# A change to a kernel

A Trainium2 kernel in raw Bass. Each change is traced through the code before it is run; then its result is given, and at the end why.

## The inputs

From the reference program:

~~~python
D_MODEL = 2048
BATCH = 1
SEQ = 256
DEPTH = 1
DEC_BATCH = 8
DEC_SEQ = 1
PAST_LEN = 256
PAGE_SIZE = 128
N_META = 16
SB_HEADS = 16
SB_HEAD_DIM = 64
D_ATTN = SB_HEADS * SB_HEAD_DIM
SB_SCALE = SB_HEAD_DIM ** -0.5
SB_BIAS_INIT = -7.0
Q_BLOCK = 128
D_CONV = D_MODEL // 2
CONV_WIDTH = 31
PEER_HEADS = 8
PEER_N_KEYS = 128
PEER_N_EXPERTS = PEER_N_KEYS * PEER_N_KEYS
PEER_QUERY_DIM = 256
PEER_HALF = PEER_QUERY_DIM // 2
PEER_TOPK = 16
PEER_TOKEN_CHUNK = 128
IN_COLS = 3 * D_ATTN + 2 * D_CONV + 2 * D_MODEL
SPLITS = (D_ATTN, 2 * D_ATTN, 3 * D_ATTN, 3 * D_ATTN + 2 * D_CONV, 3 * D_ATTN + 2 * D_CONV + D_MODEL)
RMS_EPS = 1e-6
LN_EPS = 1e-5
kernel_name = "hybrid_stickbreak_conformer_peer_step"
_drawn_inputs = setup_inputs
def setup_inputs(seed: int = 0) -> dict:
    key = jax.random.key(seed)
    ks = jax.random.split(key, 24)
    n_pages = PAST_LEN // PAGE_SIZE
    n_used = DEC_BATCH * n_pages
    n_pool = n_used + (n_used + 3) // 4
    f32 = jnp.float32
    def nrm(k, shape, scale):
        return jax.random.normal(k, shape, f32) * scale
    page_table = jax.random.permutation(ks[0], n_pool)[:n_used].reshape(DEC_BATCH, n_pages).astype(jnp.int32)
    return {
        'x_prompt': nrm(ks[1], (BATCH, SEQ, D_MODEL), 1.0),
        'x_sample': nrm(ks[2], (DEC_BATCH, DEC_SEQ, D_MODEL), 1.0),
        'cache_k': nrm(ks[3], (DEPTH, n_pool, PAGE_SIZE, SB_HEADS, SB_HEAD_DIM), 1.0),
        'cache_v': nrm(ks[4], (DEPTH, n_pool, PAGE_SIZE, SB_HEADS, SB_HEAD_DIM), 1.0),
        'state_conv': nrm(ks[5], (DEPTH, DEC_BATCH, CONV_WIDTH - 1, D_CONV), 0.5),
        'page_table': page_table,
        'meta_tokens': nrm(ks[6], (N_META, D_MODEL), 1.0),
        'norm_mix_g': 1.0 + nrm(ks[7], (DEPTH, D_MODEL), 0.02),
        'w_in': nrm(ks[8], (DEPTH, D_MODEL, IN_COLS), D_MODEL ** -0.5),
        'sb_bias': SB_BIAS_INIT + nrm(ks[22], (DEPTH, SB_HEADS), 0.1),
        'w_dw': nrm(ks[9], (DEPTH, CONV_WIDTH, D_CONV), CONV_WIDTH ** -0.5),
        'b_dw': nrm(ks[10], (DEPTH, D_CONV), 0.02),
        'conv_ln_g': 1.0 + nrm(ks[11], (DEPTH, D_CONV), 0.02),
        'conv_ln_b': nrm(ks[12], (DEPTH, D_CONV), 0.02),
        'w_branch_attn': nrm(ks[13], (DEPTH, D_ATTN, D_MODEL), D_ATTN ** -0.5),
        'w_branch_conv': nrm(ks[14], (DEPTH, D_CONV, D_MODEL), D_CONV ** -0.5),
        'w_out': nrm(ks[15], (DEPTH, D_MODEL, D_MODEL), D_MODEL ** -0.5),
        'norm_ffn_g': 1.0 + nrm(ks[16], (DEPTH, D_MODEL), 0.02),
        'w_query': nrm(ks[17], (DEPTH, D_MODEL, PEER_HEADS * PEER_QUERY_DIM), D_MODEL ** -0.5),
        'sub_keys': nrm(ks[18], (DEPTH, 2, PEER_N_KEYS, PEER_HALF), PEER_HALF ** -0.5),
        'expert_u': nrm(ks[19], (DEPTH, PEER_N_EXPERTS, D_MODEL), D_MODEL ** -0.5),
        'expert_v': nrm(ks[20], (DEPTH, PEER_N_EXPERTS, D_MODEL), 0.5 * PEER_HEADS ** -0.5),
        'norm_final_g': 1.0 + nrm(ks[21], (D_MODEL,), 0.02),
    }
def setup_inputs(seed=0):
    import zlib
    import numpy as np
    out = dict(_drawn_inputs(seed))
    spreads = {}
    factors = {'cache_k': 3.058,
     'cache_v': 2.873,
     'sb_bias': 8.0,
     'b_dw': 3.749,
     'conv_ln_g': 4.952,
     'conv_ln_b': 5.439,
     'w_branch_attn': 2.854,
     'norm_ffn_g': 4.301,
     'norm_final_g': 2.759}
    for name, (base, spread) in spreads.items():
        noise = np.random.default_rng([zlib.crc32(name.encode()), seed]).standard_normal(out[name].shape)
        drawn = base * np.exp(spread * noise) if base else spread * noise
        out[name] = __import__('jax').numpy.asarray(drawn.astype(out[name].dtype))
    for name, factor in factors.items():
        out[name] = (out[name] * factor).astype(out[name].dtype)
    return out
~~~

## The kernel

This version passes the check below. Parts that the changes do not touch are left out, as marked.

~~~python
from contextlib import ExitStack
import concourse.bass as bass
from concourse import mybir
F32 = mybir.dt.float32
F32R = mybir.dt.float32r
U32 = mybir.dt.uint32
I32 = mybir.dt.int32
ACT = mybir.ActivationFunctionType
ALU = mybir.AluOpType
AX_X = mybir.AxisListType.X
P = 128
D = 2048
KD = D // P
SEQ, DEC, META = 256, 8, 16
LIVE = SEQ + DEC
NT = LIVE + META
# ... lines 17 to 26 left out
HALF = 8
QT = HALF // 2
RAW, SPLIT = 4, 4
AHEAD = 3
# ... lines 31 to 35 left out
PAIR_QRY = PAIR_OUT + T_QRY // 2
PAIR_U = PAIR_QRY + NK // 2
HEAD_SPLITS = 28
# ... lines 39 to 43 left out
TT, RT = 3, 2
# ... lines 45 to 54 left out
def program(nc, ctx, weights, xT, gains, u_tiles, expert_v, v_rows, cache_k, cache_v, stateT, page_table, sb_bias,
# ... lines 56 to 65 left out
    raw = place("raw", 0, [P, RAW, HALF, P])
    hi = [place(f"hi{s}", at["raw"] + 2048 * s, [P, QT, P], F32R) for s in range(SPLIT)]
    lo = [place(f"lo{s}", at["hi3"] + 2048 * s, [P, QT, P], F32R) for s in range(SPLIT)]
# ... lines 69 to 71 left out
    gain = place("gain", at["iota"], [P, 3, KD])
# ... lines 73 to 96 left out
    X = 38400
    assert early <= X
    gates = place("gates", X, [P, 2 * KD, LIVE])
    h2 = [place("h2_hi", X, [P, KD, LIVE], F32R), place("h2_lo", X + 16896, [P, KD, LIVE], F32R)]
    Y = X + 33792
    x = place("x", Y, [P, KD, NT])
# ... lines 103 to 109 left out
    Z = at["tmp"]
    h = [place("h_hi", Z, [P, KD, NT], F32R), place("h_lo", Z + 17920, [P, KD, NT], F32R)]
# ... lines 112 to 117 left out
    sqs = place("sqs", Z + 17920, [P, KD, NT])
# ... lines 119 to 157 left out
    mx = [place("mx_hi", QK + 33792, [P, KD, LIVE], F32R), place("mx_lo", QK + 50688, [P, KD, LIVE], F32R)]
# ... lines 159 to 165 left out
    raw2 = [place("raw2_hi", QK, [P, KD, LIVE], F32R), place("raw2_lo", QK + 16896, [P, KD, LIVE], F32R)]
# ... lines 167 to 202 left out
    x2 = place("x2", X, [P, KD, LIVE])
# ... lines 204 to 212 left out
    ps = ctx.enter_context(nc.psum_tensor("ps", [P, 8, 512], F32))
# ... lines 214 to 219 left out
    x2_dram = nc.dram_tensor("x2_spill", [P, KD, LIVE], F32, kind="Internal").ap()
    def sem(name):
        return ctx.enter_context(nc.semaphore(name))
    raw_in = [[sem(f"raw_in{s}_{r}") for r in range(2)] for s in range(RAW)]
# ... lines 224 to 231 left out
    def vwait(dve):
        dve.wait_ge(vec_step, steps["vec"])
    a_halves = weights
    def load_half(sp, c, s, src):
        for r in range(2):
            sp.wait_ge(hi_done, 2 * c + r + 1)
            sp.wait_ge(lo_done, 2 * c + r + 1)
            sp.dma_start(raw[:, s, QT * r:QT * r + QT].rearrange("p a b -> p (a b)"),
                         src[:, QT * P * r:QT * P * (r + 1)]).then_inc(raw_in[s][r], 16)
    def raw_quarter(k):
        return raw[:, k // 2 % RAW, QT * (k % 2):QT * (k % 2) + QT]
    def split_hi(act, q0, k):
        act.wait_ge(raw_in[k // 2 % RAW][k % 2], 2 * q0 + 16 * (k // (2 * RAW)) + 16)
        act.wait_ge(mm_done, q0 + k + 1)
        nc.scalar.copy(hi[k % SPLIT][:], raw_quarter(k)).then_inc(hi_done, 1)
    def split_lo(dve, q0, k):
        dve.wait_ge(hi_done, q0 + k + 2 * RAW + 1)
        dve.wait_ge(mm_done, q0 + k + 1)
        nc.vector.tensor_tensor(lo[k % SPLIT][:], raw_quarter(k), hi[k % SPLIT][:].bitcast(F32),
# ... lines 251 to 259 stand in the diff
        pe.wait_ge(lo_done, q0 + k + 2 * RAW + 1)
        for j in range(QT):
            m = pe.matmul(out, lo[k % SPLIT][:, j], rhs[0][:, first + j, 0:n], start=False,
                          stop=stop and j == QT - 1)
        m.then_inc(mm_done, 1)
    def pe_tile(pe, i, b, rhs, n, bank=None):
        for r in range(4):
            quarter_products(pe, 8 * i, 4 * b + r, ps[:, b if bank is None else bank, 0:n], rhs, QT * r, n,
                             r == 0, r == 3)
    def pe_pairs(pe, first, last, rhs, n):
        with pe.Fori(first, last) as i:
            for b in range(2):
                pe.wait_ge(tile_free[b], i + 1)
                pe_tile(pe, i, b, rhs, n)
    def four(split, eng, i, b):
        for k in range(4 * b + AHEAD, 4 * b + AHEAD + 4):
            split(eng, 8 * i, k)
    def act_pairs(act, first, last, even, odd):
        with act.Fori(first, last) as i:
            for b, read in ((0, even), (1, odd)):
                four(split_hi, act, i, b)
                if read:
                    tile_done(act, i, b)
# ... lines 283 to 285 left out
    CALL = (None, 0, KC, KC + KD)
    CALL_N = KD
# ... lines 288 to 300 left out
    def dve_rstd(dve, n, rt, rs, tp, nth, dim, e, at_bank=7):
        dve.wait_ge(root_ready, nth)
        vchain(nc.vector.tensor_scalar(tp[:, 0:n], ps[:, at_bank, 0:n], 1.0 / dim, eps[:, e:e + 1], ALU.mult, ALU.add))
        vchain(nc.vector.scalar_tensor_tensor(out=rs[:, 0:n], in0=rt[:, 0:n], scalar=-0.5, in1=rt[:, 0:n],
                                              op0=ALU.mult, op1=ALU.mult))
        vwait(dve)
        vchain(nc.vector.tensor_tensor(rs[:, 0:n], rs[:, 0:n], tp[:, 0:n], ALU.mult))
        vwait(dve)
        vchain(nc.vector.scalar_tensor_tensor(out=rs[:, 0:n], in0=rs[:, 0:n], scalar=1.5, in1=rt[:, 0:n],
                                              op0=ALU.add, op1=ALU.mult))
        vwait(dve)
    def norm_scaled(src, slots, s, j, g, rs, n):
        nc.vector.scalar_tensor_tensor(out=slots[:, s, 0:n], in0=src[:, j, 0:n],
                                       scalar=gain[:, g, j:j + 1] if isinstance(j, int) else gain[:, g, bass.ds(j, 1)],
                                       in1=rs[:, 0:n], op0=ALU.mult, op1=ALU.mult).then_inc(norm_ready, 1)
# ... lines 316 to 322 left out
    def pe_tile_follow(pe, i, b, rhs, n, ready, count):
        for r in range(4):
            pe.wait_ge(ready, count + QT * (r + 1))
            quarter_products(pe, 8 * i, 4 * b + r, ps[:, b, 0:n], rhs, QT * r, n, r == 0, r == 3)
    zeros_made, w_zeroed = sem("zeros_made"), sem("w_zeroed")
    x_in = [sem(f"x_in{c}") for c in range(4)]
    gain_in, vec_in, const_ready = sem("gain_in"), sem("vec_in"), sem("const_ready")
    raw_h_hi, raw_h_lo = sem("raw_h_hi"), sem("raw_h_lo")
    fill0, glu_done = sem("fill0"), sem("glu_done")
    x_sq_dve = sem("x_sq_dve")
# ... lines 333 to 380 left out
    tap_at.update({t: TAPS_DONE + n for n, t in enumerate(rest)})
    TAPS_LEFT = len(rest)
    TAPS_IN = 3 * [7, 6, 6, 4, 4, 4, 6, 7] + [8, 8, 7, 5, 4, 4, 6, 2]
    STATE_AT = [1, 4, 6, 9, 12, 14, 17, 20]
    assert sum(TAPS_IN) >= TAPS_LEFT and len(STATE_AT) == KC
    ZCOLS = [slice(0, (ZW + ZM) // 2), slice((ZW + ZM) // 2, ZW + ZM)]
    def slot(i):
        return 2 * (i % 2) + i // 2
    def main_of(t, i):
        return t[:, 256 * slot(i):256 * slot(i) + 256]
    def last_of(t, i):
        return t[:, 1024 + P * slot(i):1024 + P * slot(i) + P]
    def main_bank(i):
        return ps[:, 2 + i % 2, 256 * (i // 2):256 * (i // 2) + 256]
    def last_bank(i):
        return ps[:, 4 + 2 * (i % 2), P * (i // 2):P * (i // 2) + P]
    def taps_of(t):
        ends = [min(TAPS_LEFT, sum(TAPS_IN[:n])) for n in (t, t + 1)]
        return range(*ends)
    with nc.Block() as block:
# ... lines 401 to 415 stand in the diff
            def stream(first, last):
                with sp.Fori(first, last) as i:
                    for s in range(RAW):
                        load_half(sp, 4 * i + s, s, a_halves[4 * i + s])
            stream(1, PAIR_V + 2)
            for b in range(2):
                sp.wait_ge(tile_free[b], PAIR_V + 1)
            sp.dma_start(kvT.rearrange("(j p) t -> p j t", p=P), qkv[:, KA:3 * KA, :]).then_inc(kv_done, 16)
            stream(PAIR_V + 2, PAIR_GLU + 2)
            sp.wait_ge(conv_done, 3 * KC)
            sp.dma_start(conv_p.rearrange("(j p) t -> p j t", p=P), cv[:, :, META + SEQ:]).then_inc(kv_done, 16)
            stream(PAIR_GLU + 2, PAIR_IN - 1)
            sp.wait_ge(st_new, 1)
            sp.dma_start(conv_s.rearrange("p j b t -> p (j b t)"), st[:, 1:KC * DEC * PADC + 1]).then_inc(kv_done, 16)
            stream(PAIR_IN - 1, PAIR_IN + 1)
            sp.wait_ge(kv_done, 16 * 3)
        @block.gpsimd
        def _(pool):
            pool.sem_inc(tile_free[0], 1)
# ... lines 435 to 499 left out
            pool.wait_ge(tile_free[1], PAIR_V + 1)
            for n in range(4):
                pool.wait_ge(page_in[n], 16 * 5)
            for r in range(2):
                for odd in range(2):
                    c = 2 * META * odd + META * r
                    pool.wait_ge(bd_ready, 4 + 2 * r + odd)
                    nc.gpsimd.tensor_copy(
                        kvbd[HD * r:HD * r + HD].rearrange("p (j o) c -> p j o c", o=2)[:, :, odd, c:c + META],
                        qkv[HD * r:HD * r + HD, KA:3 * KA].rearrange("p (j o) t -> p j o t", o=2)[:, :, odd, LIVE:NT])\
                        .then_inc(bd_ready, 1)
            pool.wait_ge(bd_ready, 8)
            for n in range(NP + 4, 2 * NP):
                pool.wait_ge(page_used, n // 4 * 4)
                page(n)
            pool.wait_ge(st_free, 1)
            nc.gpsimd.tensor_copy(st[:, PADC:PADC + KC * DEC * PADC].rearrange("p (q t) -> p q t", t=PADC)[:, :, 0],
                                  stn[:].rearrange("p j b -> p (j b)")).then_inc(st_new, 1)
        @block.scalar
        def _(act):
# ... lines 520 to 535 stand in the diff
                return f
            def glu_gate(i):
                act.wait_ge(glu_done, i - PAIR_V + 1)
                nc.scalar.activation(sg[:], ps[:, 0, 0:NT], ACT.Sigmoid).then_inc(tile_free[0], 1)
            def gate_out(i, b):
                nc.scalar.copy(gates[:, 2 * (i - PAIR_GLU) + b, :], ps[:, b, 0:LIVE]).then_inc(tile_free[b], 1)
            def hi_one(t, r):
                split_hi(act, 8 * (PAIR_GLU + t // 2), 4 * (t % 2) + AHEAD + r)
            def zero_cells(m):
                act.wait_ge(zeros_made, 1)
                act.dma_start(w_dram[ZERO_N * m:ZERO_N * m + ZERO_N].rearrange("n p t -> p n t"),
                              spread(zeros[:], 1, ZERO_N)).then_inc(w_zeroed, 16)
            def out(t):
                tile_done(act, PAIR_GLU + t // 2, t % 2)
                gate_out(PAIR_GLU + t // 2, t % 2)
                if t % 2:
                    zero_cells(t // 2)
            def gate_tile(t):
                for r in range(4):
                    hi_one(t, r)
                out(t)
            def keep_z(g):
                act.wait_ge(z_ready, 2 * (g + 1))
                for i in (0, 2, 1, 3):
                    nc.scalar.activation(main_of(z, i), main_bank(i), ACT.Identity,
                                         bias=bias[:, GH * g + i:GH * g + i + 1]).then_inc(z_kept, 1)
                act.wait_ge(last_ready, 2 * (g + 1))
                for i in (0, 2, 1, 3):
                    nc.scalar.activation(last_of(z, i), last_bank(i), ACT.Identity,
                                         bias=bias[:, GH * g + i:GH * g + i + 1]).then_inc(z_kept, 1)
            def abs_z(g):
                act.wait_ge(z_masked, 3 * (g + 1))
                nc.scalar.activation(e[:], z[:], ACT.Abs).then_inc(abs_done, 1)
            def exp_z(g):
                act.wait_ge(abs_done, g + 1)
                nc.scalar.activation(e[:], e[:], ACT.Exp, scale=-1.0).then_inc(e_done, 1)
            def ln_z(g):
                act.wait_ge(e_done, g + 1)
                nc.scalar.activation(e[:], e[:], ACT.Ln, bias=1.0).then_inc(ln_done, 1)
# ... lines 575 to 588 stand in the diff
                    if j is not None:
                        norm_hi_part(act, h, work, j % 4, j, j, NT)
            act_pairs(act, PAIR_Q, PAIR_V, copy_out(0), copy_out(1))
            for i in range(PAIR_V, PAIR_GLU):
                for r in range(4):
                    split_hi(act, 8 * i, AHEAD + r)
                    if i == PAIR_SOFT and r == 3:
                        act.wait_ge(d_vec, 1)
                        nc.scalar.activation(ed[:], zd[:], ACT.Abs).then_inc(d_act, 1)
                tile_done(act, i, 0)
                glu_gate(i)
                for r in range(4):
                    split_hi(act, 8 * i, 4 + AHEAD + r)
                    if i == PAIR_SOFT and r == 0:
                        act.wait_ge(d_act, 1)
                        nc.scalar.activation(ed[:], ed[:], ACT.Exp, scale=-1.0).then_inc(d_act, 1)
                    if i == PAIR_SOFT and r == 2:
                        act.wait_ge(d_act, 2)
                        nc.scalar.activation(ed[:], ed[:], ACT.Ln, bias=1.0).then_inc(d_act, 1)
                    if i == PAIR_PAGES and r == 0:
# ... lines 609 to 653 left out
                if g == NG - 1:
                    act.wait_ge(z_ready, 2 * NG)
                    act.wait_ge(last_ready, 2 * NG)
                    act.wait_ge(zm_ready, NG)
                    act.wait_ge(o_done, 3)
                    act.wait_ge(d_vec, 3)
                    nc.scalar.copy(at_p[0][:, 0:KA // 2], attn[:, 0:KA // 2]).then_inc(at_hi, 1)
                gate_tile(t + 6)
                for r in range(4):
                    hi_one(t + 7, r)
                if g == NG - 1:
                    act.wait_ge(o_done, NG + 1)
                    nc.scalar.copy(at_p[0][:, KA // 2:KA], attn[:, KA // 2:KA]).then_inc(at_hi, 1)
                out(t + 7)
        @block.tensor
        def _(pe):
            pe.sem_inc(o_done, 1)
            pe.sem_inc(mm_done, SPLIT)
            pe.wait_ge(fill0, 3)
# ... lines 673 to 680 stand in the diff
                    pe.wait_ge(x_sum, 3)
                    for j in range(QT):
                        m = pe.matmul(ps[:, 7, 0:NT], ones[:], sqs[:, j, :], start=j == 0, stop=j == QT - 1)
                    m.then_inc(sum_ready, 1)
            pe_tile(pe, 1, 1, h2, LIVE, 3)
            pe_pairs(pe, 2, PAIR_Q, h2, LIVE)
            pe.wait_ge(tile_free[0], PAIR_Q + 1)
            pe_tile_follow(pe, PAIR_Q, 0, h, NT, norm_lo, 0)
            pe.wait_ge(tile_free[1], PAIR_Q + 1)
            pe.wait_ge(const_ready, 10 + KC)
            for j in range(KA):
                m = pe.transpose(ps[0:DEC, 2 + j // 4, P * (j % 4):P * (j % 4) + P], qkv[:, j, SEQ:LIVE], ident[:])
            m.then_inc(q_tr, 1)
            pe_tile(pe, PAIR_Q, 1, h, NT)
            pe_pairs(pe, PAIR_Q + 1, PAIR_V, h, NT)
            def gate_tile(t):
                pe.wait_ge(tile_free[t % 2], PAIR_GLU + t // 2 + 1)
                pe_tile(pe, PAIR_GLU + t // 2, t % 2, h, LIVE)
            def head(g, i):
# ... lines 700 to 729 left out
            def suffix_sums(g):
                parts = sp_hi, sp_lo
                pe.wait_ge(sp_parts, 3 * (g + 1))
                for b in range(2):
                    o = ps[:, 2 + b, :]
                    last = o.rearrange("p (i c) -> p i c", i=2)[:, :, P:256]
                    for n in range(2):
                        pe.matmul(o, neg_tri_r[:], parts[n][:, 512 * b:512 * b + 512], start=n == 0, stop=False)
                    for n in range(2):
                        pe.matmul(last, neg_ones_r[:],
# ... lines 740 to 791 left out
            for i in range(PAIR_V, PAIR_GLU):
                for b in range(2):
                    pe.wait_ge(tile_free[b], i + 1)
                    pe_tile(pe, i, b, h, NT)
# ... lines 796 to 798 left out
                    pe.wait_ge(d_act, 5)
                if PAIR_PAGES <= i < PAIR_PAGES + 4:
                    page_outputs(i - PAIR_PAGES)
            pe.wait_ge(pick_done, 2)
            pick_heads()
            pe.wait_ge(bd_ready, 8)
            values(0)
            scores(0)
            for t in range(GATE_TILES):
                gate_tile(t)
                if t in T_AFTER:
                    suffix_sums(T_AFTER.index(t))
                if t in O_AFTER:
                    if t == O_AFTER[0]:
                        pe.wait_ge(d_vec, 3)
                    outputs(O_AFTER.index(t))
                if t in Z_AFTER:
                    values(Z_AFTER.index(t))
                    scores(Z_AFTER.index(t))
        @block.vector
# ... lines 819 to 836 stand in the diff
                    .then_inc(tile_free[t % 2], 1)
            def add_squares(into, more, squares, sums):
                dve.wait_ge(x_sq, squares)
                if sums:
# ... lines 841 to 859 stand in the diff
                        q_out(0)
                        q_out(1)
                        q_out(2)
                    j = norm_at(step)
                    if j is not None:
                        if j >= 4:
                            dve.wait_ge(norm_lo, j - 3)
                            dve.wait_ge(norm_hi, j - 3)
                        norm_scaled(x, work, j % 4, j, 0, rstd, NT)
                    j = norm_at(step - 2)
                    if j is not None:
                        norm_lo_part(dve, h, work, j % 4, j, j, NT)
                if t > 2:
                    q_out(t)
            dve.wait_ge(vec_in, 16 * 5)
            dve.wait_ge(part_ready, 1)
            vchain(nc.vector.tensor_copy(page_f[:], pages[:]))
            vwait(dve)
            nc.vector.tensor_scalar(rows[:], page_f[:], float(P), part[:, 0:1], ALU.mult,
                                    ALU.add).then_inc(rows_ready, 1)
            four(split_lo, dve, PAIR_Q, 0)
            dve.wait_ge(q_tr, 1)
            nc.vector.tensor_copy(q8[:], ps[0:DEC, 2:4, :].rearrange("p a b -> p (a b)")).then_inc(q8_done, 1)
            four(split_lo, dve, PAIR_Q, 1)
# ... lines 884 to 889 left out
            def page_products(b, g):
# ... lines 891 to 894 left out
                nc.vector.tensor_tensor(prod[:], ring[:, 2 * (b % 2) + g, :], qb[b % 2][:], ALU.mult)\
# ... lines 896 to 900 left out
            def page_heads():
                dve.wait_ge(page_used, 2 * NP)
                nc.vector.tensor_tensor(vm[:].rearrange("p (h d) -> p h d", h=HEADS),
                                        ps[:, 2:4, :].rearrange("p a (h d) -> p (a h) d", d=HD),
                                        spread(mk16[:], 2, HD), ALU.mult).then_inc(vm_ready, 1)
            def glu_out(c):
                i = PAIR_V + c
                tile_done(dve, i, 1)
                dve.wait_ge(tile_free[0], i + 2)
                nc.vector.tensor_tensor(cv[:, c, PADC + META:], ps[:, 1, 0:SEQ], sg[:, 0:SEQ], ALU.mult)\
                    .then_inc(conv_done, 1)
                nc.vector.tensor_tensor(cv[:, c, PADC:PADC + META], ps[:, 1, LIVE:NT], sg[:, LIVE:NT], ALU.mult)\
                    .then_inc(conv_done, 1)
                nc.vector.tensor_tensor(stn[:, c, :], ps[:, 1, SEQ:LIVE], sg[:, SEQ:LIVE], ALU.mult)\
# ... lines 915 to 918 left out
            def first_tap(c):
                nc.vector.tensor_scalar(yc[:, c, 0:SEQ], cv[:, c, META:META + SEQ], dw[:, c, 0:1],
                                        cvec[:, 0, c:c + 1], ALU.mult, ALU.add).then_inc(tap_done, 1)
            def tap(j, k):
                return nc.vector.scalar_tensor_tensor(out=yc[:, j, 0:SEQ], in0=cv[:, j, k + META:k + META + SEQ],
                                                      scalar=dw[:, j, k:k + 1], in1=yc[:, j, 0:SEQ],
                                                      op0=ALU.mult, op1=ALU.add)
# ... lines 926 to 934 left out
            for i in range(PAIR_K, PAIR_GLU):
                b = i - PAIR_K
                for k in range(8):
                    split_lo(dve, 8 * i, AHEAD + k)
                    if b < DEC and k % 4 == 3:
                        page_products(b, k // 4)
                    last = 2 * b + k // 4 - 1
                    if 0 <= last < NP and k % 4 == 1:
                        page_sums(last // PAGES, last % PAGES)
# ... lines 944 to 953 left out
                    if i == PAIR_SOFT + 1 and k == 4:
# ... lines 955 to 959 left out
                        vchain(nc.vector.tensor_tensor(bm4[:], bias[0:GH * META].rearrange("p (g i) -> p g i", i=GH),
                                                       spread(m16[:], 1, NG), ALU.mult))
# ... lines 962 to 974 left out
            def lo_one(t, r):
                split_lo(dve, 8 * (PAIR_GLU + t // 2), 4 * (t % 2) + AHEAD + r)
# ... lines 977 to 982 left out
            def state_conv(js):
                for j in js:
                    old = st[:, DEC * PADC * j:DEC * PADC * (j + 1)].rearrange("p (b t) -> p b t", t=PADC)
                    vchain(nc.vector.tensor_tensor(stp[:], old, spread(dw[:, j, 0:PADC], 1, DEC), ALU.mult))
# ... lines 987 to 989 left out
            def state_newest():
                dve.sem_inc(st_free, 1)
                for j in range(KC):
                    vchain(nc.vector.scalar_tensor_tensor(out=yc[:, j, SEQ:LIVE], in0=stn[:, j, :],
                                                          scalar=dw[:, j, PADC:TAPS], in1=yc[:, j, SEQ:LIVE],
                                                          op0=ALU.mult, op1=ALU.add))
# ... lines 996 to 1105 left out
    def mid_sync(sp):
        sp.dma_start(x[:], xT).then_inc(x_back, 16)
        def stream(first, last):
            with sp.Fori(first, last) as i:
                for s in range(RAW):
                    load_half(sp, 4 * i + s, s, a_halves[4 * i + s])
# ... lines 1112 to 1115 left out
        sp.wait_ge(x2_done, KD)
        sp.dma_start(x2_dram, x[:, :, 0:LIVE]).then_inc(spill_done, 16)
        stream(PAIR_OUT + 1, PAIR_QRY)
        for s in range(RAW):
            load_half(sp, 4 * PAIR_QRY + s, s, u_tiles[s])
        sp.wait_ge(spill_done, 16)
    def mid_gpsimd(pool):
# ... lines 1123 to 1133 left out
        with pool.Fori(0, KD // 2) as i:
# ... lines 1135 to 1139 left out
    def mid_scalar(act):
# ... lines 1141 to 1144 left out
        for m in range(32):
            split_hi(act, 8 * (PAIR_IN + m // 8), m % 8 + AHEAD)
# ... lines 1147 to 1167 left out
        with act.Fori(PAIR_CV, PAIR_BR) as i:
            for b in range(2):
                four(split_hi, act, i, b)
# ... lines 1171 to 1173 left out
        with act.Fori(PAIR_BR, PAIR_OUT) as i:
            for b in range(2):
                four(split_hi, act, i, b)
# ... lines 1177 to 1185 left out
        four(split_hi, act, PAIR_OUT, 0)
        split_hi(act, 8 * PAIR_OUT, 4 + AHEAD)
        act_root(act, root2, 3, D, 0, LIVE)
        for k in range(1, 4):
            split_hi(act, 8 * PAIR_OUT, 4 + AHEAD + k)
            if k < 3:
                norm_hi_part(act, h2, work2, k - 1, k - 1, CALL_N + k - 1, LIVE)
        with act.Fori(PAIR_OUT + 1, PAIR_QRY) as i:
            for b in range(2):
                j = 2 * (i - PAIR_OUT) + b
                for k in range(4):
                    split_hi(act, 8 * i, 4 * b + AHEAD + k)
                    if k == 0:
                        norm_hi_part(act, h2, work2, b, j, CALL_N + j, LIVE)
    def mid_tensor(pe):
        def branch_tile(i, b, rhs):
            for r in range(4):
                quarter_products(pe, 8 * i, 4 * b + r, ps[:, 2 * b + r // 2, 0:LIVE], rhs,
                                 QT * (r % 2), LIVE, r % 2 == 0, r % 2 == 1)
# ... lines 1205 to 1222 left out
        pe_tile_follow(pe, PAIR_BR, 0, mx, LIVE, mx_lo, 0)
        pe.wait_ge(tile_free[1], PAIR_BR + 1)
        pe_tile(pe, PAIR_BR, 1, mx, LIVE)
# ... lines 1226 to 1235 left out
        pe_tile_follow(pe, PAIR_OUT, 0, raw2, LIVE, raw2_lo, 0)
        pe_sum(pe, acc2, CALL[2], KD, LIVE)
        def query_tile(i, b, at=3):
            pe.wait_ge(tile_free[b], i + 1)
            for r in range(4):
                if r == at:
                    scores(i if b else i - 1, 1 - b)
                quarter_products(pe, 8 * i, 4 * b + r, ps[:, b, 0:LIVE], raw2, QT * r, LIVE, r == 0, r == 3)
# ... lines 1244 to 1248 left out
        pe.wait_ge(norm_lo, CALL_N + KD)
        pe.wait_ge(tile_free[0], PAIR_QRY + 1)
        for r in range(4):
            if r == 2:
                scores(PAIR_QRY - 1, 1)
            quarter_products(pe, 8 * PAIR_QRY, r, ps[:, 0, 0:LIVE], h2, QT * r, LIVE, r == 0, r == 3)
# ... lines 1255 to 1259 left out
    def mid_vector(dve):
        for m in range(32):
            n = m // 4
            split_lo(dve, 8 * (PAIR_IN + m // 8), m % 8 + AHEAD)
            if m == 4:
                dve.wait_ge(mu_ready, 1)
            if 4 <= m < 8:
                for j in (2 * (m - 4), 2 * (m - 4) + 1):
                    nc.vector.scalar_tensor_tensor(out=yc[:, j, :], in0=ps[:, 6, 0:LIVE], scalar=-1.0 / DC,
                                                   in1=yc[:, j, :], op0=ALU.mult, op1=ALU.add)\
# ... lines 1270 to 1272 left out
            if 14 <= m < 18:
                for j in (2 * (m - 14), 2 * (m - 14) + 1):
                    nc.vector.tensor_tensor(yc[:, j, :], yc[:, j, :], rstd2[:], ALU.mult).then_inc(nrm_done, 1)
# ... lines 1276 to 1280 left out
            if m % 4 == 3:
                b = n % 2
                tile_done(dve, PAIR_IN + n // 2, b)
                dve.wait_ge(sig_done, 2 * n // SIG + 1)
                nc.vector.tensor_tensor(gates[:, 2 * n:2 * n + 2, :], gates[:, 2 * n:2 * n + 2, :],
                                        ps[:, 2 * b:2 * b + 2, 0:LIVE], ALU.mult).then_inc(tile_free[b], 1)
        dve.wait_ge(sig_done, 2 * KD // SIG)
        dve.wait_ge(tile_free[0], PAIR_CV + 1)
        dve.wait_ge(tile_free[1], PAIR_CV + 1)
        with dve.Fori(PAIR_CV, PAIR_BR) as i:
            for b in range(2):
                four(split_lo, dve, i, b)
                n = 2 * (i - PAIR_CV) + b
                tile_done(dve, i, b)
                nc.vector.tensor_tensor(t2[:], gates[:, bass.ds(2 * n + KD, 2), :], ps[:, 2 * b:2 * b + 2, 0:LIVE],
                                        ALU.mult).then_inc(t1_done, 1)
# ... lines 1297 to 1305 left out
        with dve.Fori(PAIR_BR, PAIR_OUT) as i:
            for b in range(2):
                four(split_lo, dve, i, b)
                t = 2 * (i - PAIR_BR) + b
                tile_done(dve, i, b)
# ... lines 1311 to 1316 left out
                nc.vector.scalar_tensor_tensor(out=raw2[1][:, t, :], in0=x[:, t, 0:LIVE],
                                               scalar=gain[:, 1, bass.ds(t, 1)],
                                               in1=raw2[0][:, t, :].bitcast(F32), op0=ALU.mult,
                                               op1=ALU.subtract).then_inc(raw2_lo, 1)
        dve.sem_inc(sc_done, 2)
        def query_out(i, b):
            tile_done(dve, i, b)
            head = i - PAIR_OUT if isinstance(i, int) else bass.ds(i - PAIR_OUT, 1)
            nc.vector.tensor_tensor(qdec[:, b, head, :], ps[:, b, SEQ:LIVE],
                                    rstd2[:, SEQ:LIVE] if isinstance(i, int) else rstd2[:, SEQ:LIVE].unsqueeze(1),
                                    ALU.mult).then_inc(dec_query, 1)
            nc.vector.tensor_tensor(qry[:, b, 0:SEQ], ps[:, b, 0:SEQ], rstd2[:, 0:SEQ], ALU.mult)\
# ... lines 1329 to 1334 left out
        four(split_lo, dve, PAIR_OUT, 0)
        split_lo(dve, 8 * PAIR_OUT, 4 + AHEAD)
        dve_rstd(dve, LIVE, root2, rstd2, tmp2, 3, D, 0)
        query_out(PAIR_OUT, 0)
        for k in range(1, 4):
            split_lo(dve, 8 * PAIR_OUT, 4 + AHEAD + k)
            if k > 1:
                norm_lo_part(dve, h2, work2, k - 2, k - 2, CALL_N + k - 2, LIVE)
# ... lines 1343 to 1346 left out
        with dve.Fori(PAIR_OUT + 1, PAIR_QRY) as i:
            for b in range(2):
# ... lines 1349 to 1353 left out
                for k in range(4):
                    split_lo(dve, 8 * i, 4 * b + AHEAD + k)
                    if k == 1:
                        norm_lo_part(dve, h2, work2, b, j, CALL_N + j, LIVE)
                keep_scores(j - 1, 1 - b)
                query_out(i, b)
        split_lo(dve, 8 * PAIR_QRY, AHEAD)
# ... lines 1361 to 1374 left out
    PAIR_H = PAIR_QRY + DEC_PAIRS
# ... lines 1376 to 1410 left out
    def halves(eng, w_part, split, between, after_pass):
        def half(p, i, k, last=2):
            c = NK * p + 8 * i + k
            for r in range(last):
                split(eng, C0 * 2 + 2 * (c - k), 2 * k + AHEAD + r)
            if k % 2 == 0 and last == 2:
                w_part(c + 2, p, i, k + 2)
            between(p, i, k)
        for p in range(2):
            if p == 0:
# ... lines 1421 to 1423 left out
                for first, last in ((FIRST, SECOND), (SECOND, LATE)):
                    between(0, None, None)
                    with eng.Fori(first, last) as i:
# ... lines 1427 to 1444 left out
    def experts_sync(sp):
# ... lines 1446 to 1450 left out
        def u_tiles_in(first, last):
            with sp.Fori(first, last) as i:
                for s in range(RAW):
# ... lines 1454 to 1458 left out
        for s in range(RAW):
# ... lines 1460 to 1479 left out
        with sp.Fori(PAIR_W, PAIR_U - 1) as i:
            for s in range(RAW):
# ... lines 1482 to 1489 left out
        for s in range(RAW):
# ... lines 1491 to 1497 left out
        for s in range(RAW):
# ... lines 1499 to 1505 left out
        def stream(first, last):
            with sp.Fori(first, last) as i:
                for s in range(RAW):
                    load_half(sp, C0 + 4 * i + s, s, expert_v[0, 4 * i + s])
        load_half(sp, C0 + RAW, 0, expert_v[0, RAW])
        spill(PAIR_U - 1, 1)
        for s in range(1, RAW):
            load_half(sp, C0 + RAW + s, s, expert_v[0, RAW + s])
# ... lines 1514 to 1517 left out
        sp.dma_start(x2[:, KD - 1], x2_dram[:, KD - 1]).then_inc(x2_in, 16)
        for first, last in ((1, CHUNKS - UP_CHUNKS - 1), (CHUNKS - UP_CHUNKS - 1, NK // 8 - 1)):
            with sp.Fori(first, last) as i:
                for h in range(2):
                    for s in range(RAW):
                        load_half(sp, C0 + 8 * i + 4 * h + 4 + s, s, expert_v[0, 8 * i + 4 * h + 4 + s])
                        if first == 1 and h == 1 and s == 0:
# ... lines 1525 to 1528 left out
        with sp.Fori(0, NK // 4) as i:
            for s in range(RAW):
# ... lines 1531 to 1582 left out
    def experts_scalar(act):
# ... lines 1584 to 1598 left out
        def up_pair(i, after):
            for k in range(8):
                split_hi(act, 8 * i, AHEAD + k)
                after(k)
                if k % 4 == 3:
                    tile_done(act, i, k // 4)
                    gelu(i, k // 4)
        def up_pairs(first, last):
            act_pairs(act, first, last, lambda i: gelu(i, 0), lambda i: gelu(i, 1))
# ... lines 1608 to 1634 left out
        halves(act, w_part, split_hi, between, after_pass)
# ... lines 1636 to 1642 left out
        for j in range(HALF, KD):
            scaled(j)
    def experts_vector(dve):
# ... lines 1646 to 1650 left out
        def lo_next(q0, n=1):
            for _ in range(n):
                split_lo(dve, q0, AHEAD + seen["split"])
                seen["split"] += 1
                if (q0, seen["split"]) in hooks:
                    hooks[q0, seen["split"]]()
        def top16(rows, tiles, scores, out, q0, base):
# ... lines 1658 to 1660 left out
            def best8(dst, idx, src):
                lo_next(q0)
                step(nc.vector.max(dst, src))
                lo_next(q0)
# ... lines 1665 to 1675 left out
            lo_next(q0)
# ... lines 1677 to 1682 left out
            for t in range(tiles):
                part_, v, ix = cand[rows, t].rearrange("p a b -> p (a b)"), top2[rows, t], pos2[rows, t]
                lo_next(q0)
# ... lines 1686 to 1690 left out
                lo_next(q0)
# ... lines 1692 to 1694 left out
            lo_next(q0)
# ... lines 1696 to 1704 left out
            for q in range(2):
                lo_next(q0)
# ... lines 1707 to 1709 left out
                lo_next(q0)
                after()
                step(nc.vector.tensor_tensor(m, m, spread(idx1f[rows, ts, q, :], 2, PK), ALU.mult))
                lo_next(q0)
# ... lines 1714 to 1724 left out
        def soft_second(b):
# ... lines 1726 to 1731 left out
            nc.vector.tensor_tensor(w, w, spread(back, 3, PK), ALU.mult).then_inc(soft, 1)
        def cells_of(b):
            heads = slice(BATCH * b, BATCH * b + BATCH)
            first, second = (chosen[:, q, 0:RT, heads] for q in range(2))
# ... lines 1736 to 1739 left out
            nc.vector.tensor_scalar(wsum[:], second, float(P), None, ALU.mult).then_inc(cell_step, 1)
            dve.wait_ge(cell_step, 2 * b + 1)
            nc.vector.tensor_tensor(wsum[:], wsum[:], first, ALU.add).then_inc(cell_step, 1)
            dve.wait_ge(cell_step, 2 * b + 2)
            for t in range(RT):
                nc.vector.tensor_scalar(widx[:, t, heads], wsum[:, t], float(TD),
                                        part[:, 0:1] if t == 0 else poff[:, 2:3], ALU.mult,
# ... lines 1747 to 1752 left out
        q0 = 8 * PAIR_QRY
        seen["split"] = 1
        lo_next(q0, 2)
# ... lines 1756 to 1760 left out
        top16(slice(0, DROWS), 1, shd, lambda q: chosen[0:DROWS, q, 2:3, 0:1, :], q0, 0)
        assert seen["split"] <= 8 * DEC_PAIRS
        lo_next(q0, 8 * DEC_PAIRS - seen["split"])
        DEC_STEPS = seen["steps"]
        seen["steps"] = 0
        for hd in range(PH):
            if hd % 2 == 0:
                q0 = 8 * PAIR_H + HEAD_SPLITS * hd
# ... lines 1769 to 1775 left out
            top16(slice(0, P), RT, sh, lambda q: chosen[:, q, 0:RT, hd:hd + 1, :], q0, base)
            lo_next(q0, HEAD_SPLITS * (hd % 2 + 1) - seen["split"])
        def sel_from_choices():
            nc.vector.tensor_scalar(poff[:, 0:1], part[:, 0:1], float(TG - DEC - P), None, ALU.add).then_inc(sel_made, 1)
            nc.vector.tensor_tensor(mod8.rearrange("p (h t) -> p h t", t=DEC),
                                    ident[:].rearrange("p (h t) -> p h t", t=DEC),
                                    spread(iota[:, 0:DEC], 1, P // DEC), ALU.mult).then_inc(sel_seen, 1)
# ... lines 1783 to 1787 left out
            first, second = (chosen[:, q, 1:3].rearrange("p t h k -> p t (h k)") for q in range(2))
            nc.vector.scalar_tensor_tensor(out=gsel[:, 1], in0=first, scalar=float(NK), in1=second,
                                           op0=ALU.mult, op1=ALU.add).then_inc(sel_made, 1)
            nc.vector.scalar_tensor_tensor(out=gsel[:, 0], in0=second, scalar=float(P), in1=first,
                                           op0=ALU.mult, op1=ALU.add).then_inc(sel_seen, 1)
            dve.wait_ge(sel_seen, 3)
            dve.wait_ge(sel_made, 2)
            for t in range(2):
                nc.vector.tensor_scalar(gsel[:, 0, t], gsel[:, 0, t], float(TG), poff[:, t:t + 1],
                                        ALU.mult, ALU.add).then_inc(sel_made, 1)
# ... lines 1798 to 1800 left out
        def idx_from_sel():
            dve.wait_ge(sel_in, 16 * sum(P // n for n in GROUPS))
            nc.vector.tensor_copy(gidx[:, 0], gch[:, 0]).then_inc(idx_made, 1)
            for p in range(2):
                nc.vector.tensor_scalar(gidx[:, 1 + p], gch[:, 1], 2.0, float(p), ALU.mult,
                                        ALU.add).then_inc(idx_made, 1)
        def times_up(m, h, nth):
            dve.wait_ge(w_in[h], 16 * nth + 16)
            wv = W[:, bass.ds(4 * m, 4), :]
            nc.vector.tensor_tensor(wv, wv, wld[:, h], ALU.mult).then_inc(w_mul, 1)
# ... lines 1811 to 1816 left out
        def add_rows(g, n, j, b, nth):
            dve.wait_ge(gat_in[b], 16 * nth + 16)
            dve.wait_ge(gat_used, n + 1)
            nc.vector.scalar_tensor_tensor(out=gacc[:, g], in0=gat[b][:], scalar=gw[:, bass.ds(j, 1)],
                                           in1=gacc[:, g], op0=ALU.mult, op1=ALU.add).then_inc(gat_used, 1)
        def weigh_rows(g):
            rows_of = slice(G_FIRST[g], G_FIRST[g] + GROUPS[g])
            dve.wait_ge(gu_in[g], 16 * GROUPS[g])
            nc.vector.tensor_tensor(gw[:, rows_of], gu[:, rows_of], gch[:, 2, rows_of], ALU.mult).then_inc(gw_made, 1)
            dve.wait_ge(gw_made, g + 1)
        weighed_groups = [0]
        def between(p, i, k):
            if i is None:
# ... lines 1830 to 1863 left out
        def after_pass(p):
            if p == 0:
                dve.wait_ge(x2_in, 16 * KD)
# ... lines 1867 to 1885 left out
        for k in range(8):
            split_lo(dve, 8 * PAIR_R, AHEAD + k)
# ... lines 1888 to 1895 left out
        def lo_pairs(first, last):
            with dve.Fori(first, last) as i:
                for k in range(8):
                    split_lo(dve, 8 * i, AHEAD + k)
# ... lines 1900 to 1908 left out
        with dve.Fori(PAIR_W, PAIR_U - 1) as i:
            for k in range(8):
                split_lo(dve, 8 * i, AHEAD + k)
                if k in (1, 3, 5):
                    weighed(i, k // 2)
        for k in range(8):
            split_lo(dve, 8 * (PAIR_U - 1), AHEAD + k)
# ... lines 1916 to 1918 left out
        halves(dve, w_part, split_lo, between, after_pass)
        dve_rstd(dve, LIVE, fin_r[:, 0], fin_r[:, 1], fin_r[:, 2], 4, D, 0, bank(0))
        for q in range(4):
            dve.wait_ge(fin_gain, HALF if q < 2 else KD if q == 3 else KD - 4)
            nc.vector.tensor_tensor(x2[:, 4 * q:4 * q + 4, :], x2[:, 4 * q:4 * q + 4, :],
                                    spread(fin_r[:, 1], 1, 4), ALU.mult).then_inc(y_done, 1)
    def experts_tensor(pe):
        pe.wait_ge(tile_free[1], PAIR_QRY + 1)
        pe_tile(pe, PAIR_QRY, 1, h2, LIVE)
        pe_pairs(pe, PAIR_QRY + 1, PAIR_U, h2, LIVE)
        def f(c, k, r, start, stop, again=False):
            pe.wait_ge(wlo_done, c + 1)
            pe.wait_ge(hi_done, 2 * C0 + 2 * c + r + 2 * RAW + 1)
            a, b = hi[(2 * k + r) % SPLIT], lo[(2 * k + r) % SPLIT]
            for j in range(QT):
                if again and j % 2 == 0:
                    pe.wait_ge(acc_hi, (QT * r + j) // 2 + 1)
# ... lines 1936 to 1938 left out
                pe.matmul(ps[:, bank(QT * r + j), 0:2 * TD], a[:, j], whl[k // 2 % 2][:, k % 2].rearrange("p a n -> p (a n)"),
                          start=start, stop=False, skip_group_check=True)
            pe.wait_ge(lo_done, 2 * C0 + 2 * c + r + 2 * RAW + 1)
            for j in range(QT):
                m = pe.matmul(ps[:, bank(QT * r + j), 0:TD], b[:, j], whl[k // 2 % 2][:, k % 2, 0], start=False, stop=stop,
# ... lines 1944 to 1993 left out
def build(nc, arrays):
# ... lines 1995 to 1999 left out
    outs = {"yT": (P, KD, LIVE), "kvT": (2 * DA, NT), "conv_p": (DC, TAPS - 1), "conv_s": (P, KC, DEC, TAPS - 1)}
# ... lines 2001 to 2006 left out
def kernel(**inputs):
# ... lines 2008 to 2027 left out
    arrays = {
        "weights": weights.reshape(-1, P, HALF * P),
        "xT": columns(tokens).transpose(0, 2, 1),
# ... lines 2031 to 2053 left out
~~~

## The check

Each version is built for the chip and then run in the instruction-level simulator with its race detector on. The run must end, and the outputs must be finite and agree with the reference within bounds. A version can fail by a data race, a semaphore race, a deadlock, NaN or inf, wrong values, a read of memory that it has not written, or a refusal by the build. The simulator fills memory that was never written with NaN and refuses most reads of bytes that still belong to an earlier tile.

## Change 1, to the kernel above

~~~diff
--- before.py
+++ after.py
@@ -251,9 +251,11 @@
                                 ALU.subtract).then_inc(lo_done, 1)
     def tile_done(eng, i, b):
         eng.wait_ge(mm_done, 8 * i + 4 * b + 4 + SPLIT)
-    def quarter_products(pe, q0, k, out, rhs, first, n, start, stop):
+    def quarter_products(pe, q0, k, out, rhs, first, n, start, stop, ready=None):
         pe.wait_ge(hi_done, q0 + k + 2 * RAW + 1)
         for j in range(QT):
+            if ready is not None:
+                pe.wait_ge(ready, first + j + 1)
             a = hi[k % SPLIT][:, j]
             pe.matmul(out, a, rhs[0][:, first + j, 0:n], start=start and j == 0, stop=False)
             pe.matmul(out, a, rhs[1][:, first + j, 0:n], start=False, stop=False)
@@ -401,15 +403,19 @@
         @block.sync
         def _(sp):
             def first_quarter(n):
-                s, r = n // 2, n % 2
-                sp.dma_start(raw[:, s, QT * r:QT * r + QT].rearrange("p a b -> p (a b)"),
-                             a_halves[s][:, QT * P * r:QT * P * (r + 1)]).then_inc(raw_in[s][r], 16)
+                s, b = n // 2, n % 2
+                h, r = 2 * b + s // 2, s % 2
+                sp.dma_start(raw[:, s, QT * b:QT * b + QT].rearrange("p a b -> p (a b)"),
+                             a_halves[h][:, QT * P * r:QT * P * (r + 1)]).then_inc(raw_in[s][b], 16)
             sp.dma_start(gain[:], gains).then_inc(gain_in, 16)
-            for c in range(4):
+            sp.dma_start(x[:, 0:2], xT[:, 0:2]).then_inc(gain_in, 16)
+            first_quarter(0)
+            sp.dma_start(x[:, 2:QT], xT[:, 2:QT]).then_inc(x_in[0], 16)
+            first_quarter(1)
+            for c in range(1, 4):
                 sp.dma_start(x[:, QT * c:QT * c + QT], xT[:, QT * c:QT * c + QT]).then_inc(x_in[c], 16)
-                first_quarter(c)
-            for n in range(4, 2 * RAW):
-                first_quarter(n)
+                first_quarter(2 * c)
+                first_quarter(2 * c + 1)
             for t, src in ((dw, w_dwT), (cvec, conv_vecs), (bias, sb_bias), (pages, page_table)):
                 sp.dma_start(t[:], src).then_inc(vec_in, 16)
             sp.dma_start(st[:, 0:KC * DEC * PADC], stateT.rearrange("p j b t -> p (j b t)")).then_inc(vec_in, 16)
@@ -520,16 +526,19 @@
             act.sem_inc(hi_done, 2 * RAW)
             act.wait_ge(fill0, 3)
             nc.scalar.activation(root[:, 0:2], eps[:], ACT.Copy, scale=1.0)
-            act.wait_ge(gain_in, 16)
+            act.wait_ge(gain_in, 32)
             def x_square(j):
                 nc.scalar.square(sqs[:, j, :], x[:, j, :]).then_inc(x_sq, 1)
             for c in range(4):
-                act.wait_ge(x_in[c], 16)
                 for j in range(QT * c, QT * c + QT):
+                    if j >= 2:
+                        act.wait_ge(x_in[c], 16)
                     nc.scalar.activation(h2[0][:, j, :], x[:, j, 0:LIVE], ACT.Copy, scale=gain[:, 0, j:j + 1])\
                         .then_inc(raw_h_hi, 1)
-                if c < AHEAD:
-                    split_hi(act, 0, c)
+                    if j % QT == 1:
+                        split_hi(act, 0, 2 * c)
+                if c < 3:
+                    split_hi(act, 0, 2 * c + 1)
             def copy_out(b):
                 def f(i):
                     nc.scalar.copy(qkv[:, 2 * i + b, :], ps[:, b, 0:NT]).then_inc(tile_free[b], 1)
@@ -575,14 +584,12 @@
             def exp_t(g):
                 act.wait_ge(t_added, 2 * (g + 1))
                 nc.scalar.activation(e[:], z[:], ACT.Exp).then_inc(a_ready, 1)
-            for k in range(4):
-                split_hi(act, 0, AHEAD + k)
-                for j in range(3 * k, 3 * k + 3):
-                    x_square(j)
             for t in range(1, 2 * PAIR_Q):
                 for k in range(4):
                     step = 4 * (t - 2) + k - LATER
                     split_hi(act, 8 * (t // 2), 4 * (t % 2) + AHEAD + k)
+                    for j in range(3 * k, 3 * k + 3 if t == 1 else 0):
+                        x_square(j)
                     if step == 0:
                         act_root(act, root, 1, D, 0, NT)
                     j = norm_at(step - 1)
@@ -673,8 +680,10 @@
             for _ in range(5):
                 pe.matmul(ps[:, 6, :].rearrange("p (a b) -> p a b", a=4), ones[:], spread(ones[:], 1, 4),
                           start=True, stop=True)
-            pe_tile_follow(pe, 0, 0, h2, LIVE, raw_h_lo, 0)
-            pe_tile(pe, 0, 1, h2, LIVE)
+            for r in range(4):
+                for b in range(2):
+                    quarter_products(pe, 0, 2 * r + b, ps[:, b, 0:LIVE], h2, QT * r, LIVE, r == 0, r == 3,
+                                     None if b else raw_h_lo)
             for r in range(4):
                 quarter_products(pe, 8, r, ps[:, 2, 0:LIVE], h2, QT * r, LIVE, r == 0, r == 3)
                 if r == LATER - 1:
@@ -819,18 +828,21 @@
         def _(dve):
             dve.sem_inc(lo_done, 2 * RAW)
             dve.sem_inc(glu_done, 1)
-            dve.wait_ge(gain_in, 16)
+            dve.wait_ge(gain_in, 32)
             for c in range(4):
-                dve.wait_ge(x_in[c], 16)
                 for j in range(QT * c, QT * c + QT):
+                    if j >= 2:
+                        dve.wait_ge(x_in[c], 16)
                     dve.wait_ge(raw_h_hi, j + 1)
                     nc.vector.scalar_tensor_tensor(out=h2[1][:, j, :], in0=x[:, j, 0:LIVE], scalar=gain[:, 0, j:j + 1],
                                                    in1=h2[0][:, j, :].bitcast(F32), op0=ALU.mult,
                                                    op1=ALU.subtract).then_inc(raw_h_lo, 1)
-                if c < AHEAD:
-                    split_lo(dve, 0, c)
+                    if j % QT == 1:
+                        split_lo(dve, 0, 2 * c)
+                if c < 3:
+                    split_lo(dve, 0, 2 * c + 1)
             def q_out(t):
-                tile_done(dve, t // 2, t % 2)
+                tile_done(dve, t // 2, t % 2 if t > 1 else 1)
                 bank = t if t < 4 else t % 2
                 nc.vector.scalar_tensor_tensor(out=qkv[:, t, 0:LIVE], in0=ps[:, bank, 0:LIVE], scalar=HD ** -0.5,
                                                in1=rstd[:, 0:LIVE], op0=ALU.mult, op1=ALU.mult)\
@@ -841,19 +853,19 @@
                     dve.wait_ge(x_sum, sums)
                 nc.vector.tensor_tensor(sqs[:, into:into + QT, :], sqs[:, into:into + QT, :],
                                         sqs[:, more:more + QT, :], ALU.add).then_inc(x_sum, 1)
-            for k in range(4):
-                split_lo(dve, 0, AHEAD + k)
-                j = KD - 4 + k
-                nc.vector.tensor_tensor(sqs[:, j, :], x[:, j, :], x[:, j, :], ALU.mult).then_inc(x_sq_dve, 1)
-            add_squares(0, QT, 2 * QT, 0)
             for t in range(1, 2 * PAIR_Q):
                 for k in range(4):
                     step = 4 * (t - 2) + k - LATER
                     split_lo(dve, 8 * (t // 2), 4 * (t % 2) + AHEAD + k)
-                    if t == 1 and k == 1:
+                    if t == 1:
+                        j = KD - 4 + k
+                        nc.vector.tensor_tensor(sqs[:, j, :], x[:, j, :], x[:, j, :], ALU.mult).then_inc(x_sq_dve, 1)
+                    if t == 2 and k == 0:
+                        add_squares(0, QT, 2 * QT, 0)
+                    if t == 2 and k == 1:
                         dve.wait_ge(x_sq_dve, 4)
                         add_squares(2 * QT, 3 * QT, 3 * QT, 0)
-                    if t == 1 and k == 2:
+                    if t == 2 and k == 2:
                         add_squares(0, 2 * QT, 3 * QT, 2)
                     if step == 0:
                         dve_rstd(dve, NT, root, rstd, tmp, 1, D, 0)
~~~

### Trace

1. Hunks in order.
- `quarter_products` gains `ready`, giving a PE wait before each hi column.
- Sync: `first_quarter` remaps raw slots; x columns 0:2 arrive under `gain_in`, 2:4 under `x_in[0]`, and quarters go out in pairs.
- Scalar prologue: `gain_in` 32, an `x_in` wait per column from 2 on, and splits 0 to 6 inside the column loop.
- Scalar loop: the old block of splits 3 to 6 with twelve `x_square` goes; the squares move to t = 1.
- PE: tiles 0 and 1 of pair 0 interleave over banks 0 and 1.
- Vector prologue: same shape as scalar. `q_out` uses tile index 1 for t = 0 and 1.
- Vector loop: the four DVE squares move to t = 1, and the `add_squares` calls to t = 2, k = 0, 1, 2.

2. Does each raw slot hold what PE multiplies? n=0: s=0, b=0, h=0, r=0. n=1: h=2, r=0. n=2: s=1, b=0, h=0, r=1. n=3: h=2, r=1. n=4: s=2, h=1, r=0. n=7: s=3, b=1, h=3, r=1. Halves 0 and 1 are tile 0, halves 2 and 3 tile 1, so split n holds quarter n//2 of tile n%2. PE calls `quarter_products(pe, 0, 2 * r + b, ps[:, b, 0:LIVE], h2, QT * r, ...)`: k=2r+b, output bank b, rhs columns 4r onward. For k=5, r=2, b=1: slot 2, half 1, loaded from half 3, quarter 0, which is tile 1's third quarter. The pairing matches.

3. Are all eight quarters loaded once? Quarters 0 and 1 precede the loop, then c=1,2,3 issue 2c and 2c+1, giving 2 to 7. Each `raw_in[s][b]` gets 16. `raw_quarter(k)` reads slot k//2, half k%2, the same indices. Split 8 waits for 32 on `raw_in[0][0]`; its load waits for `hi_done` and `lo_done` at 9, with both preset to 8, so split 0 of both kinds has finished with the bytes. No overwrite is possible there.

4. x and gains. Two DMAs share `gain_in`, and the Trainium skill's DMA page warns that a partial count across two in-flight DMAs proves nothing. Both printed waits ask for 32, the full sum, so gain and columns 0 and 1 have landed. Column 2 waits for `x_in[0]` at 16, which only `x[:, 2:QT]` raises; columns 4, 8 and 12 wait for their own semaphores. Other `gain_in` waits, if any, are in omitted lines.

5. Is each h2 column ready for PE? Product 0 waits for `raw_h_lo` 1, 2, 3, 4 before columns 0 to 3. DVE raises it after writing h2[1], itself behind `raw_h_hi` j+1, so h2[0] is covered. Product 1 has `ready` None but follows product 0 on the same queue and reads the same columns. Product 6 waits for 13 to 16 and product 7 reuses them. Lo-part matmuls read `rhs[0][:, first + j]`, already awaited.

6. Prologue cycles. ACT: columns 0,1, split 0, columns 2,3, split 1; columns 4,5, split 2, 6,7, split 3; 8,9, split 4, 10,11, split 5; 12,13, split 6, 14,15. Split 4 waits for `mm_done` 5; the preset is 4, so product 0 must finish, needing lo split 0 and `raw_h_lo` 4. DVE reaches both once ACT has issued columns 0 to 3. Split 5 needs product 1, hence lo split 1, which only needs hi split 1. Split 6 needs product 2, with `raw_h_lo` 8 and lo split 2, all behind ACT's columns 0 to 7. DVE's lo 6 waits for `hi_done` 15, seven splits. Nothing waits on something behind itself.

7. Is the split sequence gapless? The prologue makes 0 to 6; at t = 1, `4 * (t % 2) + AHEAD + k` gives 7, 8, 9, 10; t = 2 gives 8+3=11 onward. Split 7 needs product 3, split 10 product 6. Buffer k%4 is free when product k-4 is done, which is exactly `mm_done` k+1. Contiguous on both engines.

8. PSUM. Two accumulation groups are open at once, in bank 0 and bank 1. A starting matmul clears bits only in its own 2 KiB bank, and `start and j == 0` occurs once per bank, with stop at r=3. Tile 0 now completes at product 6 and tile 1 at product 7. `q_out(0)` and `q_out(1)` wait `tile_done(dve, 0, 1)`: 4+4+4=12, eight products. DVE therefore reads neither bank while PE writes it. `q_out(2)` waits for 8+0+4+4=16, twelve products, unchanged.

9. Squares. ACT at t=1 writes columns 0-2, 3-5, 6-8, 9-11. DVE writes 12 to 15. `add_squares(0, QT, 2 * QT, 0)` waits for `x_sq` 8; the second waits for `x_sq_dve` 4 and `x_sq` 12; the third waits for `x_sum` 2. ACT issues all twelve before its t=2. The adds' inputs are ordered. `sqs` shares Z+17920 with h_lo, but `norm_lo_part` starts after `dve_rstd` waits for `root_ready`, so the sum matmul precedes that write.

10. Do the moved adds still precede the consumer? PE waits for `x_sum` 3 after product 8+LATER-1. The third add sits behind `split_lo` 13, which waits for `mm_done` 14: products 0 to 9 done. With LATER = 1, PE would wait after product 8 while DVE needs product 9, a deadlock; `step == 0` would also fall at t=2, k=1, before the add. With LATER = 2, PE has issued product 9 first, and DVE at t=2, k=2 runs the add before the `if step == 0` block. ACT at the same k has issued hi split 13 before `act_root`. With 3 or 4 the margin is larger. LATER's definition is left out, so this stays conditional. PE's `r == LATER - 1` confines it to 1 through 4.

11. Later trips. At t=2, k=0 DVE does lo split 11 (products to 7 done), then the first add. For t=3, splits 15 to 18 follow with `q_out(3)` at the end. The totals of `x_sum`, `x_sq`, `x_sq_dve`, `tile_free` and `mm_done` are as before: 3, 12, 4, one per tile, one per product. The omitted pool lines could wait on some of these, but their final values are unchanged.

12. Weighing. Mapping, counts, banks and prologue waits close. The riskiest new access is DVE's read of bank 0 in `q_out(0)` beside interleaved tiles, closed by `t % 2 if t > 1 else 1`. The residual risk is a deadlock if LATER is 1, which three of its four possible values avoid; the adds at k = 0, 1, 2 fit LATER of at least 2. The forecast is a pass, with deadlock as the alternative.

Verdict before the run: it passes the check (chance of passing: 77 in 100).

### Result

The version passed the check. It also gave the right result on a Trainium2 chip.

## Why change 1 passed

A near version failed with a semaphore race:

~~~text
SemaphoreRace: Activation (I-778) waits for semaphore $124 x_in0 >= 16, which can be met by SP (I-166) (incremented it to 16) and also by SP (I-168) (incremented it to 32): on hardware the wait may pass after either.
~~~

From that version to this one:

~~~diff
--- before.py
+++ after.py
@@ -408,13 +408,11 @@
                 sp.dma_start(raw[:, s, QT * b:QT * b + QT].rearrange("p a b -> p (a b)"),
                              a_halves[h][:, QT * P * r:QT * P * (r + 1)]).then_inc(raw_in[s][b], 16)
-            def x_part(c, first, last):
-                sp.dma_start(x[:, first:last], xT[:, first:last]).then_inc(x_in[c], 16)
             sp.dma_start(gain[:], gains).then_inc(gain_in, 16)
-            x_part(0, 0, 2)
+            sp.dma_start(x[:, 0:2], xT[:, 0:2]).then_inc(gain_in, 16)
             first_quarter(0)
-            x_part(0, 2, QT)
+            sp.dma_start(x[:, 2:QT], xT[:, 2:QT]).then_inc(x_in[0], 16)
             first_quarter(1)
             for c in range(1, 4):
-                x_part(c, QT * c, QT * c + QT)
+                sp.dma_start(x[:, QT * c:QT * c + QT], xT[:, QT * c:QT * c + QT]).then_inc(x_in[c], 16)
                 first_quarter(2 * c)
                 first_quarter(2 * c + 1)
@@ -529,10 +527,11 @@
             act.wait_ge(fill0, 3)
             nc.scalar.activation(root[:, 0:2], eps[:], ACT.Copy, scale=1.0)
-            act.wait_ge(gain_in, 16)
+            act.wait_ge(gain_in, 32)
             def x_square(j):
                 nc.scalar.square(sqs[:, j, :], x[:, j, :]).then_inc(x_sq, 1)
             for c in range(4):
                 for j in range(QT * c, QT * c + QT):
-                    act.wait_ge(x_in[c], 32 if c == 0 and j >= 2 else 16)
+                    if j >= 2:
+                        act.wait_ge(x_in[c], 16)
                     nc.scalar.activation(h2[0][:, j, :], x[:, j, 0:LIVE], ACT.Copy, scale=gain[:, 0, j:j + 1])\
                         .then_inc(raw_h_hi, 1)
@@ -830,8 +829,9 @@
             dve.sem_inc(lo_done, 2 * RAW)
             dve.sem_inc(glu_done, 1)
-            dve.wait_ge(gain_in, 16)
+            dve.wait_ge(gain_in, 32)
             for c in range(4):
                 for j in range(QT * c, QT * c + QT):
-                    dve.wait_ge(x_in[c], 32 if c == 0 and j >= 2 else 16)
+                    if j >= 2:
+                        dve.wait_ge(x_in[c], 16)
                     dve.wait_ge(raw_h_hi, j + 1)
                     nc.vector.scalar_tensor_tensor(out=h2[1][:, j, :], in0=x[:, j, 0:LIVE], scalar=gain[:, 0, j:j + 1],
~~~

The easiest place to break was the early arrival of x columns 0 and 1. Block 0 of x now comes in two DMAs, both in flight.

In the near version both raise `x_in[0]`, through `x_part(0, 0, 2)` and `x_part(0, 2, QT)`. For j = 0 and 1 the engines wait for 16 (`32 if c == 0 and j >= 2 else 16`). The message names this: the Activation wait `x_in0 >= 16` can be met by SP I-166 or by SP I-168. The DVE wait has the same form; the message does not name it.

The passing version sends columns 0 and 1 with `.then_inc(gain_in, 16)`. ACT and DVE wait for `gain_in` at 32, the sum of its two printed DMAs, so no partial count is used. `x_in[0]` keeps one DMA, and `if j >= 2:` guards its wait for 16.

The rule comes from the message. The Trainium skill's page "DMA: Bandwidth & Descriptors" gives the chip's reason: the engines of a DMA finish independently, so 16 on a shared semaphore may mix increments of both and prove neither complete. Harm to the near version on a chip is likely, but not run.

The trace in hindsight. The forecast was right. Step 4 decided it: two DMAs share `gain_in`, both waits ask for the full 32, and `x_in[0]` has a single DMA. That is the difference from the near version. Steps 6 to 8 recount correctly: split 4 needs `mm_done` 5, lo split 6 needs `hi_done` 15, and `q_out(0)` waits for 12, which is eight products plus the preset 4.

Step 10 rested on the left-out value of `LATER`. Its conditional deadlock needs `LATER` = 1: the wait would follow product 8, while the third add sits behind `mm_done` 14, products 0 to 9. The pass settles that this deadlock is absent. Step 4 also left other `gain_in` waits open, and the simulator found no race there.

To carry over. When a load is split into two DMAs so that compute can start on the first part, check that no wait asks for a partial count of a semaphore both raise, unless the increment it does not count is ordered after that wait or after the increments it counts: otherwise each wait must take the full sum, or have a semaphore of its own.
